# A change to a kernel

A Trainium2 kernel in raw Bass. Each change is traced through the code before it is run; then its result is given, and at the end why.

## The inputs

From the reference program:

~~~python
D_MODEL = 1024
BATCH = 1
SEQ = 256
DEPTH = 1
N_BRANCH = 4
BRANCH_W = D_MODEL // 2
DN_HEADS = 4
DN_DK = BRANCH_W // DN_HEADS
DN_DV = BRANCH_W // DN_HEADS
DN_CHUNK = 64
CONV_W = 4
GM_GROUPS = 4
GM_CH = BRANCH_W // GM_GROUPS
GM_CHUNK = 128
SW_HEADS = 8
SW_KV_HEADS = 2
SW_HD = BRANCH_W // SW_HEADS
SW_WINDOW = 128
SW_BLOCK = 128
MEM_LEN = 256
XM_HEADS = 4
XM_HD = BRANCH_W // XM_HEADS
EPS = 1e-6
NEG_INF = -1e30
IN_SPLITS = [
    3 * BRANCH_W,
    BRANCH_W,
    DN_HEADS,
    DN_HEADS,
    2 * BRANCH_W,
    BRANCH_W,
    SW_HEADS * SW_HD,
    SW_KV_HEADS * SW_HD,
    SW_KV_HEADS * SW_HD,
    BRANCH_W,
    XM_HEADS * XM_HD,
    BRANCH_W,
    N_BRANCH * D_MODEL,
]
D_IN = sum(IN_SPLITS)
DEPTH_2 = 2
N_MIXERS = 2
RMS_EPS = 1e-6
FFN_HIDDEN = 2816
Q_BLOCK = 128
NEG = -1e30
MLA_HEADS = 16
MLA_Q_LORA = 384
MLA_KV_LORA = 256
MLA_NOPE = 64
MLA_ROPE = 32
MLA_V = 64
ROPE_THETA = 10000.0
NSA_HEADS = 16
NSA_GROUPS = 4
NSA_QK = 64
NSA_V = 64
def setup_inputs(seed=0):
    out = dict(first_inputs(seed))
    for name, value in second_inputs(seed + 1).items():
        if name != "x":
            out[name + "_2"] = value
    return out
def setup_inputs(seed=0):
    import zlib
    import numpy as np
    out = dict(_drawn_inputs(seed))
    spreads = {}
    factors = {'norm_mem': 5.956,
     'sinks': 6.086,
     'ffn_norm_a_2': 8.0,
     'mix_norm_2': 8.0,
     'ffn_norm_b_2': 8.0,
     'final_norm_2': 32.648,
     'mla_q_norm_2': 8.0,
     'mla_kv_norm_2': 8.0,
     'nsa_cmp_pos_k_2': 22.44,
     'nsa_cmp_pos_v_2': 30.912,
     'rel_bias_2': 4.884}
    for name, (base, spread) in spreads.items():
        noise = np.random.default_rng([zlib.crc32(name.encode()), seed]).standard_normal(out[name].shape)
        drawn = base * np.exp(spread * noise) if base else spread * noise
        out[name] = __import__('jax').numpy.asarray(drawn.astype(out[name].dtype))
    for name, factor in factors.items():
        out[name] = (out[name] * factor).astype(out[name].dtype)
    return out
~~~

## The kernel

This version passes the check below. Parts that the changes do not touch are left out, as marked.

~~~python
import numpy as np
from contextlib import ExitStack
import concourse.bass as bass
from concourse import mybir
F32 = mybir.dt.float32
F32R = mybir.dt.float32r
ALU = mybir.AluOpType
ACT = mybir.ActivationFunctionType
AX = mybir.AxisListType
P = 128
S = 256
TT = S // P
D = 1024
KC = D // P
# ... lines 15 to 17 left out
EPS = 1e-6
# ... lines 19 to 63 left out
GATE_AND_UP = {f"f{f}{part}{i}" for f in range(4) for part in "gu" for i in range(FT)}
# ... lines 65 to 122 left out
def lay_out(a):
# ... lines 124 to 126 left out
    def narrow(w, c0, n):
        return cols(np.concatenate([w[:, c0:c0 + n], np.zeros((D, P - n), np.float32)], axis=1), 0, P)
# ... lines 129 to 156 left out
    for n in range(NBR):
        for h in range(2):
            for g in range(2):
                put(f"gate{n}{h}{g}", cols(w_in[512 * g:512 * g + 512], o_g + D * n + 512 * h, 512))
# ... lines 161 to 165 left out
    for f in range(4):
        ab, l = "ab"[f % 2], f // 2
        g, u, d = (a[f"ffn_{ab}_w_{x}_2"][l] for x in ("gate", "up", "down"))
        for i in range(FT):
            put(f"f{f}g{i}", cols(g, CW * i))
            put(f"f{f}u{i}", cols(u, CW * i))
            put(f"f{f}d{i}", cols(d[CW * i:CW * (i + 1)], 0, D))
# ... lines 173 to 175 left out
    last = np.concatenate([win_m[:, 512:640], np.zeros((D, 64), np.float32), rope, rope[:, 16:],
# ... lines 177 to 184 left out
    put("uk", cols(np.ascontiguousarray(kv[:, :, 0]).reshape(MLA_KVL, D), 0, D))
    put("uv", cols(np.ascontiguousarray(kv[:, :, 1]).reshape(MLA_KVL, D), 0, D))
    for n, name in enumerate(("nkc", "nvc", "nks", "nvs", "nkw", "nvw")):
        put(name, cols(win_n, D + CW * n))
# ... lines 189 to 204 left out
    tok = lambda v: v[0].reshape(TT, P, D).transpose(1, 0, 2)
# ... lines 206 to 209 left out
    arrays = {
# ... lines 211 to 213 left out
        "post": np.broadcast_to(a["norm_post"][0], (P, D)),
        "final": np.broadcast_to(a["final_norm_2"], (P, D)),
# ... lines 216 to 220 left out
def build(nc, A, out):
    ctx = ExitStack()
    with ctx:
# ... lines 224 to 230 left out
        x = sb("x", [P, TT, D])
        xs = sb("xs", [P, TT, D])
# ... lines 233 to 238 left out
        SCR = 14336
# ... lines 240 to 248 left out
        scr = sb("scr", [P, SCR])
# ... lines 250 to 286 left out
        at_buf = carve(scr, [("s", 1024), ("p", 1024)])
        at_s = [at_buf["s"][:, 0:512], at_buf["s"][:, 512:1024], xs[:, 0, 0:512]]
        at_p = [at_buf["p"][:, 512 * i:512 * i + 512] for i in range(2)]
        xm = carve(scr, [("k", 1024), ("v", 1040), ("q", 1024), ("z", 1024), ("y", 1024)], 2048)
        sw = carve(scr, [("v", 272), ("k", 1024), ("q", 2048), ("z", 1024), ("y", 1024)], 7184)
        gm = carve(scr, [("u", 1024), ("z", 1024), ("v", 1024), ("w", 512), ("wt", 512), ("sq", 1024)], 2048)
        dn = carve(scr, [("cin", 3120), ("cact", 3072), ("tok", 3072), ("kb", 1024), ("rw", 512),
                         ("kt", 1024), ("qt", 1024), ("qgt", 512), ("kd", 512)])
        mg = carve(scr, [("sg", 2048), ("prod", 2048), ("m", 2048), ("o", 2048), ("post", 1024)])
        ff = carve(scr, [("sg", 512), ("h", 512), ("g", 512), ("u", 512)])
        ml = carve(scr, [("buf", 2048), ("q", 4096), ("k", 4096), ("y", 2048), ("v1", 1040)])
# ... lines 298 to 300 left out
        mlb = carve(scr, [("sq", 1280), ("rows", 512)])
        ch_ = yth.rearrange("p n k s -> p (n k) s")[:, 4:9]
        cl_ = ytl.rearrange("p n k s -> p (n k) s")[:, 0:5]
        ns = carve(scr, [("q", 2048), ("qs", 4096), ("ks", 2048), ("bias", 4096), ("xk", 1280),
# ... lines 305 to 311 left out
        def s_(name):
            if name not in sems:
                sems[name] = ctx.enter_context(nc.semaphore(name))
            return sems[name]
        raw_here = [s_(f"raw_here{i}") for i in range(SLOTS)]
        w_high, w_low, w_used = s_("w_high"), s_("w_low"), s_("w_used")
        bank_done = [s_("bank_done0"), s_("bank_done1")]
# ... lines 319 to 362 left out
        class Chain:
            def __init__(self, eng, name):
                self.eng, self.sem, self.n = eng, s_(name), 0
# ... lines 366 to 375 left out
        TURNS = {
            "mem": (xs, 8, "mem") + NTM, "pre": (xs, 8, "pre", nth, ntl),
# ... lines 378 to 388 left out
        turned, turn_high, turn_low = s_("turned"), s_("turn_high"), s_("turn_low")
# ... lines 390 to 404 left out
        def act_turn(act, name, banks=slice(None)):
            _, _, gain, high_, _ = TURNS[name]
            for b, count, chunks in turn_banks(name)[banks]:
# ... lines 408 to 411 left out
                else:
                    for c in chunks:
                        at = 256 * (c - 2 * b)
                        last = nc.scalar.activation(high_[:, c, :], ps[b][:, at:at + 256], ACT.Copy,
                                                    scale=vcol(gain, c))
# ... lines 417 to 434 left out
        x_ready = s_("x_ready")
        UPDATES = ["post", "ffn0", "mla", "ffn1", "ffn2", "nsa", "ffn3"]
        NORM_OF = {"f0": "post", "mx0": "ffn0", "f1": "mla", "f2": "ffn1", "mx1": "ffn2", "f3": "nsa",
                   "final": "ffn3"}
        PARTS = 4
        def updated(name, part=PARTS - 1):
            return PARTS * UPDATES.index(name) + part + 1
        def by_rows(name):
            return NORM_OF[name].startswith("ffn")
        NORMS = ["mem", "pre", "post", "f0", "mx0", "f1", "f2", "mx1", "f3", "final"]
        SCALED = ["pre"]
        LATE = ["f0", "mx0", "f1", "f2", "mx1", "f3"]
        SPREAD = ["mem", "f0", "f1", "f2", "mx1", "f3"]
        norm_src = {"mem": scr[:, 0:TT * D].rearrange("p (t c) -> p t c", t=TT)}
        norm_ss = {n: tiny(TT) for n in NORMS}
        norm_ms = {n: tiny(TT) for n in NORMS}
        norm_rs = {n: tiny(TT) for n in NORMS}
        half_rs = {f"f{f}": tiny(TT) for f in range(4)}
        half_root = s_("half_root")
        power = tiny(16)
        one_col = tiny(1)
        mark_col = tiny(1)
        MEAN = D ** -0.5
        part_mean = {"post": tiny(TT * 2), "final": tiny(TT * 2)}
        squared, final_squared = s_("squared"), 4
        norm_sum, norm_root, norm_scaled = (s_(n) for n in ("norm_sum", "norm_root", "norm_scaled"))
        def act_norm(act, name, tiles=range(TT)):
            src = norm_src.get(name, x)
            for t in tiles:
# ... lines 464 to 467 left out
                if name in NORM_OF:
                    act.wait_ge(x_ready, updated(NORM_OF[name], 2 * t + 1 if name == "f0" else 2 + t))
                nc.scalar.activation(xs[:, t, :], src[:, t, :], ACT.Square,
                                     accum_out=norm_ss[name][:, t:t + 1]).then_inc(norm_sum, 1)
        def pool_norm(pool, ch, name, tiles=range(TT)):
            n = NORMS.index(name)
            for t in tiles:
                pool.wait_ge(norm_sum, TT * n + t + 1)
                ch.link(nc.gpsimd.tensor_scalar(norm_ms[name][:, t:t + 1], norm_ss[name][:, t:t + 1], 1.0 / D, EPS,
                                                ALU.mult, ALU.add))
                nc.gpsimd.tensor_tensor(norm_rs[name][:, t:t + 1], norm_ms[name][:, t:t + 1], power[:, 0:1],
                                        ALU.pow).then_inc(norm_root, 1)
        def pool_both_norms(pool, ch, name):
            n = NORMS.index(name)
            pool.wait_ge(norm_sum, TT * n + TT)
            ch.link(nc.gpsimd.tensor_scalar(norm_ms[name], norm_ss[name], 1.0 / D, EPS, ALU.mult, ALU.add))
            nc.gpsimd.tensor_tensor(norm_rs[name], norm_ms[name], power[:, 0:TT], ALU.pow).then_inc(norm_root, TT)
        def pool_first_part(pool, ch, name, t, count):
            pool.wait_ge(squared, count)
            part = part_mean[name][:, 2 * t:2 * t + 1]
            ch.mark(nc.gpsimd.tensor_scalar(part, part, 1.0, EPS, ALU.mult, ALU.add))
        def pool_last_part(pool, ch, name, t, count):
            at = TT * NORMS.index(name) + t + 1
            ch.join()
            pool.wait_ge(squared, count)
            nc.gpsimd.tensor_tensor(norm_ms[name][:, t:t + 1], part_mean[name][:, 2 * t:2 * t + 1],
                                    part_mean[name][:, 2 * t + 1:2 * t + 2], ALU.add).then_inc(norm_sum, 1)
            pool.wait_ge(norm_sum, at)
            nc.gpsimd.tensor_tensor(norm_rs[name][:, t:t + 1], norm_ms[name][:, t:t + 1], power[:, 0:1], ALU.pow)\
                .then_inc(norm_root, 1)
        def root_here(eng, name, t=TT - 1):
            eng.wait_ge(norm_root, TT * NORMS.index(name) + t + 1)
        def dve_norm(dve, name):
            src = norm_src.get(name, x)
            for t in range(TT):
                root_here(dve, name, t)
                nc.vector.tensor_scalar(xs[:, t, :], src[:, t, :], norm_rs[name][:, t:t + 1], None, ALU.mult)\
                    .then_inc(norm_scaled, 1)
        def pe_norm(pe, name):
            n = SCALED.index(name)
            for t in range(TT):
                pe.wait_ge(norm_scaled, TT * n + t + 1)
                for b, _, chunks in turn_banks(name):
                    for c in chunks:
                        at = 256 * (c - 2 * b) + P * t
                        last = nc.tensor.transpose(ps[b][:, at:at + P], xs[:, t, P * c:P * c + P], ident)
# ... lines 514 to 516 left out
        late_turned, late_high, late_low, late_spread, late_root = (
            s_("late_" + n) for n in ("turned", "high", "low", "spread", "root"))
        root_row = scr[:, SCR - 256:SCR]
# ... lines 520 to 522 left out
        def late_at(name, chunk):
            return KC * LATE.index(name) + chunk + 1
        def pair_at(name, chunk):
            return PARTS * LATE.index(name) + chunk // 2 + 1
        def pe_late_turn(pe, name, t, chunks, part):
            pe.wait_ge(x_ready, updated(NORM_OF[name], part))
# ... lines 529 to 532 left out
        def act_late_turn(act, name, chunks):
            for c in chunks:
                if c % 2 == 0:
                    act.wait_ge(late_turned, pair_at(name, c))
                ins = nc.scalar.activation(nth[:, c, :], late_bank(name, c), ACT.Copy, scale=vcol(LATE_GAIN[name], c))
# ... lines 538 to 545 left out
        def pool_late_root(pool, ch, name):
# ... lines 547 to 550 left out
            if name in half_rs:
                root_here(pool, name)
                nc.gpsimd.tensor_scalar(half_rs[name], norm_rs[name], 0.5, 1.0, ALU.mult, ALU.mult).then_inc(half_root, 1)
# ... lines 554 to 557 left out
        def pe_late_root(pe, name):
            root_here(pe, name)
            if name in LATE:
                pe.wait_ge(late_low, late_at(name, KC - 1))
            for t in range(TT):
                last = nc.tensor.transpose(root_bank(name)[:, P * t:P * t + P], across(norm_rs[name][:, t:t + 1]), ident)
            last.then_inc(late_spread, 1)
        def act_late_root(act, name):
            n = SPREAD.index(name)
            act.wait_ge(late_spread, n + 1)
            nc.scalar.activation(root_row[:, :], root_bank(name)[:, 0:S], ACT.Copy).then_inc(late_root, 1)
        def root_row_here(eng, name):
            eng.wait_ge(late_root, SPREAD.index(name) + 1)
# ... lines 571 to 610 left out
        def pe_plain(pe, name, kind, after=None, acts=NT_):
# ... lines 612 to 632 left out
        half_done = s_("half_done")
        def half_here(eng, name):
            eng.wait_ge(half_done, HALVES.index(name) + 1)
# ... lines 636 to 711 left out
        for h in range(XM_H):
            UNITS.append(dict(products=[(xm["q"][:, S * h:S * h + S], xm["k"][:, S * h:S * h + S])],
                              v=[v[:, h, :] for v in xm_v], d=P, causal=False, mask=None, scale=P ** -0.5))
        for h in range(SW_H):
            kv = h // (SW_H // SW_KV)
            UNITS.append(dict(products=[(sw_qs[:, h, :], k[:, kv, :]) for k in sw_ks],
                              v=[v[:, kv, :] for v in sw_v_], d=64, causal=True, mask=window, scale=SW_D ** -0.5))
        for h in range(MLA_H):
            UNITS.append(dict(products=[(r3(ml["q"], MLA_H)[:, h, :], r3(ml["k"], MLA_H)[:, h, :])],
                              v=[v[:, h, :] for v in ml_v_], d=64, causal=True, mask=causal, scale=None))
        for kk, vv in (("ks", "vs"), ("kw", "vw")):
            for h in range(NSA_H):
                g = h // NSA_R
                UNITS.append(dict(products=[(ns_qs[:, h, :], k[:, g, :]) for k in ns_ks[kk]],
                                  v=[v[:, g, :] for v in ns_v[vv]],
                                  d=64, causal=True, mask=r3(ns["bias"], NSA_H)[:, h, ::-1], scale=NSA_D ** -0.5))
# ... lines 728 to 731 left out
        at_scored, at_max, at_exp, at_turned, at_out, at_read = (
            s_(n) for n in ("at_scored", "at_max", "at_exp", "at_turned", "at_out", "at_read"))
        at_copied = [s_("at_copied0"), s_("at_copied1")]
        at_weighted = s_("at_weighted")
# ... lines 736 to 871 left out
        def act_units(act, first, n, lead, sinks=False, y=None, splits=(), behind={}):
            for a in range(first, first + n + 3):
# ... lines 874 to 877 left out
                if a < first + n:
# ... lines 879 to 889 left out
                    for t in (1, 0):
                        c = cols_of(u, t)
                        last = nc.scalar.activation(at_s[b][:, c], src[:, c], ACT.Exp,
                                                    scale=-1.0 if u["causal"] else u["scale"],
# ... lines 894 to 904 left out
        def dve_scores(dve, ch, a, sinks):
# ... lines 906 to 913 left out
            for t in (1, 0):
                c = cols_of(u, t)
                m = u["mask"] if t == 1 else u["mask"][:, P:2 * P]
                scale = q_negscale[:, t:t + 1] if u["scale"] is None else -u["scale"]
                most = neg_sink[:, a - SW0:a - SW0 + 1] if sinks else 3e38
                last = nc.vector.tensor_tensor_reduce(at_s[b][:, c], ps[a % 2][:, c], m, scale, most, ALU.add, ALU.min,
                                                      at_nm[r][:, t:t + 1])
            last.then_inc(at_max, 1)
        def dve_single_units(dve, ch, first, n, evac, lead, last_loads):
            for a in range(first, first + n + 4):
# ... lines 924 to 935 left out
                if a < first + n:
                    nc.vector.tensor_scalar(at_nm[a % RING], at_mx[a % RING], -UNITS[a]["scale"], None, ALU.mult)\
# ... lines 938 to 940 left out
        def dve_units(dve, ch, first, n, evac, lead, sinks=False, y=None, weigh=None, splits=()):
            for a in range(first, first + n + 5):
# ... lines 943 to 946 left out
                if ready:
# ... lines 948 to 950 left out
                    if sinks:
                        ch.mark(nc.vector.tensor_tensor(by_unit(at_sums[p % 3]), sums, by_unit(at_sinkexp[p % 3]), ALU.add))
# ... lines 953 to 976 left out
        zeroed, mixer_root = s_("zeroed"), s_("mixer_root")
        ZEROED = ["sw_k", "first_ones", "conv", "mla_ones", "xk", "xv", "vc", "cmp", "nsa_ones"]
        MIXERS = ["gm", "dn_in", "dn_out"]
        def zeroed_here(eng, name):
            eng.wait_ge(zeroed, ZEROED.index(name) + 1)
        def mixer_root_here(eng, name):
            eng.wait_ge(mixer_root, MIXERS.index(name) + 1)
        out_written = s_("out_written")
        first_here = [s_(f"first_here{b}") for b in range(3)]
        second_here = s_("second_here")
        first_high, first_low = s_("first_high"), s_("first_low")
        mem_here, ident_here, x_here, row_here = [s_("mem_here0"), s_("mem_here1")], s_("ident_here"), s_("x_here"), \
            s_("row_here")
# ... lines 990 to 995 left out
        sw_turned = s_("sw_turned")
        sw_vt = xm["q"][:, 0:S]
        gm_loaded, gm_sum, gm_vn, gm_wmask, gm_mixed, gm_y, gm_high, gm_low = (
            s_("gm_" + n) for n in ("loaded", "sum", "vn", "wmask", "mixed", "y",
# ... lines 1000 to 1018 left out
        d_kbt = xs[:, 0, :]
        d_level = xs[:, 1, 0:LEVELS * P].rearrange("p (l i) -> p l i", l=LEVELS)
# ... lines 1021 to 1025 left out
        (dn_conv, dn_act, dn_turn, dn_tok, dn_sum, dn_ready, dn_fm, dn_fa, dn_fd, dn_absz,
         dn_exps, dn_g, dn_gcs, dn_gcd, dn_egs, dn_diff, dn_ed, dn_kk, dn_la, dn_lm, dn_p, dn_pc, dn_y,
         dn_t, dn_u, dn_uc, dn_wc, dn_o0, dn_sc, dn_vnd, dn_osum, dn_out,
         dn_level, dn_tap0, dn_bas, dn_back, dn_side, dn_gcr) = (
            s_("dn_" + n) for n in ("conv", "act", "turn", "tok", "sum", "ready", "fm", "fa", "fd",
# ... lines 1031 to 1056 left out
        stack_high, stack_low = s_("stack_high"), s_("stack_low")
# ... lines 1058 to 1079 left out
        def dve_low_keys(keys, n, src, part=slice(None)):
            for (own, to, k), (_, _, high_) in list(zip(key_parts(keys[1], n), key_parts(keys[0], n)))[part]:
                last = nc.vector.tensor_tensor(k[to], src[own], high_[own].bitcast(F32), ALU.subtract)
            return last
        ff_gcross, ff_ucross, ff_gsum, ff_usum, ff_gnorm, ff_gate, ff_h, ff_hhigh, ff_hlow, ff_quarter = (
            s_("ff_" + n) for n in ("gcross", "ucross", "gsum", "usum", "gnorm", "gate", "h", "hhigh", "hlow",
# ... lines 1086 to 1093 left out
        def pe_ffn(pe, f, follow=None):
# ... lines 1095 to 1143 left out
            def down(t, c, i=None, first=False):
                weights_here(pe, t, i)
                pe.wait_ge(ff_hlow, val(c + 1, by(i, 1)))
                w = slot(t, 2, D)
# ... lines 1148 to 1155 left out
            def last_down(t, c):
                weights_here(pe, t)
                pe.wait_ge(ff_hlow, c + 1)
                w = slot(t, 2, D)
# ... lines 1160 to 1245 left out
        def dve_ffn(dve, f, follow=None, tail={}):
            tb = TILE[f"f{f}g0"]
            n0 = FT * f
            def gate_sum(c, i=None):
# ... lines 1250 to 1252 left out
                nc.vector.tensor_tensor(r3(ff["g"], 2), halves(gate_ps)[0], r3(ff["sg"], 2), ALU.add).then_inc(ff_gsum, 1)
# ... lines 1254 to 1256 left out
            def up_sum(c, i=None):
                dve.wait_ge(ff_ucross, val(c + 1, by(i, 1)))
                nc.vector.tensor_tensor(r3(ff["u"], 2), halves(up_ps)[0], r3(ff["u"], 2), ALU.add).then_inc(ff_usum, 1)
# ... lines 1260 to 1269 left out
            def update(q):
# ... lines 1271 to 1276 left out
                nc.vector.scalar_tensor_tensor(out=xo, in0=ps[2 * tt + half][:, :],
                                               scalar=half_rs[f"f{f}"][:, tt:tt + 1], in1=xo, op0=ALU.mult,
                                               op1=ALU.add).then_inc(x_ready, 1)
# ... lines 1280 to 1330 left out
        mg_sig, mg_mul, mg_add, mg_post = (s_("mg_" + n) for n in ("sig", "mul", "add", "post"))
# ... lines 1332 to 1420 left out
        def dve_merge_half(dve, n, half, turned_before=False):
# ... lines 1422 to 1429 left out
            for tt in range(TT):
# ... lines 1431 to 1438 left out
                nc.vector.tensor_tensor(mg["m"][:, c], old, mg["prod"][:, c], ALU.add).then_inc(mg_add, 1)
        (ml_chigh, ml_sum, ml_ms, ml_rs, ml_spread, ml_rows, ml_kvm, ml_kvhigh, ml_kvlow, ml_kr,
         ml_krd, ml_qrd, ml_q, ml_qa, ml_qd, ml_ka, ml_kd, ml_va, ml_vd, ml_v) = (
            s_("ml_" + n) for n in ("chigh", "sum", "ms", "rs", "spread", "rows", "kvm", "kvhigh",
# ... lines 1443 to 1460 left out
        (ns_w1, ns_tbl, ns_line, ns_linec, ns_lined, ns_bias, ns_hid, ns_kc, ns_cmpd, ns_vc,
         ns_cs, ns_cm, ns_ce, ns_posed, ns_ct, ns_ctc, ns_co, ns_cy, ns_pos, ns_gt, ns_gate) = (
            s_("ns_" + n) for n in ("w1", "tbl", "line", "linec", "lined", "bias", "hid", "kc",
                                    "cmpd", "vc", "cs", "cm", "ce", "posed", "ct", "ctc", "co", "cy",
                                    "pos", "gt", "gate"))
        n_gate = tiny(TT * 48)
        n_hid = [tiny(64), tiny(64)]
        n_pos, n_kc = tiny(2), tiny(NSA_G * 2 * NCMP)
        n_mx, n_sum, n_inv, n_cg = (tiny(TT * NSA_H) for _ in range(4))
        n_ag = [tiny(2 * TT) for _ in range(2)]
        kc2 = n_kc.rearrange("p (g two n) -> p g two n", g=NSA_G, two=2)
        w2s = sb("w2s", [P, 2, 64])
        poss = r3(tiny(CMP_L), 2)
        sc = xs[:, 0, :].rearrange("p (t h n) -> p t h n", t=TT, h=NSA_H)
        sct = xs[:, 1, :]
        gate3 = n_gate.rearrange("p (t h b) -> p t h b", t=TT, h=NSA_H)
        xx5 = [r3(ns["xk"], NSA_G + 1), r3(nl["xv"], NSA_G + 1)]
        w1s = nl["w1"].rearrange("p (m j f) -> p m j f", m=2, j=CMP_L // 2)
        vcd = r3(nl["vc"], NSA_G)
        nbias = r3(ns["bias"], NSA_H)
        ny = as3(nl["y"], TT)
# ... lines 1482 to 1488 stand in the diff
        def x_quarter(q):
            return x[:, q // 2, 512 * (q % 2):512 * (q % 2) + 512]
        block = ctx.enter_context(nc.Block())
        @block.sync
        def _(sp):
            sp.dma_start(norm_src["mem"][:, 0, :], A["mem"][:, 0, :]).then_inc(mem_here[0], 16)
            sp.dma_start(norm_src["mem"][:, 1, :], A["mem"][:, 1, :]).then_inc(mem_here[1], 16)
            for b in range(4):
                c = slice(512 * b, 512 * b + 512)
                sp.dma_start(raw[0][:, c], A["stream"][0, :, c]).then_inc(raw_here[0] if b == 3 else first_here[b], 16)
            for b, here in enumerate((second_here, raw_here[1])):
                c = slice(1024 * b, 1024 * b + 1024)
                sp.dma_start(raw[1][:, c], A["stream"][1, :, c]).then_inc(here, 16)
            for t in range(2, SLOTS):
                sp.dma_start(raw[t][:], A["stream"][t]).then_inc(raw_here[t], 16)
            for t in range(SLOTS, 2 * SLOTS):
                sp.wait_ge(w_low, t - SLOTS + 1)
                sp.dma_start(raw[t % SLOTS][:], A["stream"][t]).then_inc(raw_here[t % SLOTS], 16)
                if t == SLOTS:
                    sp.dma_start(x[:, :, :], A["x"]).then_inc(x_here, 16)
                    sp.dma_start(con[:, CON["upto"]:NCON], A["con"][:, CON["upto"]:NCON]).then_inc(row_here, 16)
                    sp.dma_start(row[:], A["row"]).then_inc(row_here, 16)
            def sp_tiles(sp, first, end):
                with sp.Fori(first, end) as i:
                    for c in range(SLOTS):
                        tile = sp.snap(i * SLOTS + c)
                        sp.wait_ge(w_low, i * SLOTS + (c - SLOTS + 1))
                        sp.dma_start(raw[c][:], A["stream"][bass.ds(tile, 1)].rearrange("o p w -> (o p) w"))\
                            .then_inc(raw_here[c], 16)
            def sp_tile(sp, t):
                sp.wait_ge(w_low, t - SLOTS + 1)
                sp.dma_start(raw[t % SLOTS][:], A["stream"][t]).then_inc(raw_here[t % SLOTS], 16)
            def sp_turned_queries(sp):
                sp.wait_ge(ml_qd, 2)
                for j in range(4):
                    for n in range(2):
                        sp.dma_start(mq[64 + 32 * n:96 + 32 * n, 4 * j:4 * j + 4, :], ml_turned[n][32 * j:32 * j + 32])\
                            .then_inc(ml_qrd, 16)
            latent = TILE["uv"] // SLOTS
            sp_tiles(sp, 2, latent)
            for t in range(SLOTS * latent, SLOTS * latent + SLOTS):
                sp_tile(sp, t)
                if t == TILE["uv"]:
                    sp_turned_queries(sp)
# ... lines 1533 to 1542 stand in the diff
            nc.gpsimd.memset(sw["k"], 0.0).then_inc(zeroed, 1)
            ch.mark(nc.gpsimd.memset(power, -0.5))
            ch.link(nc.gpsimd.memset(one_col, 1.0))
            for v in xm_v + sw_v_:
                last = nc.gpsimd.memset(v[:, :, v.shape[2] - 1:v.shape[2]], 1.0)
            last.then_inc(zeroed, 1)
            pool.wait_ge(ident_here, 16)
            pool_late_root(pool, ch, "mem")
            pool_norm(pool, ch, "pre")
            pool.wait_ge(turn_low, turn_done("ym"))
            pool.dma_start(gm["w"], A["spatial"].rearrange("p g q -> p (g q)")).then_inc(gm_loaded, 16)
            pool.dma_start(xs[:, 1, 0:LEVELS * P], A["level"]).then_inc(dn_level, 16)
            pool.wait_ge(gm_sum, TT)
            ch.link(nc.gpsimd.tensor_scalar(gm_ms, gm_ss, 1.0 / BW, EPS, ALU.mult, ALU.add))
            nc.gpsimd.tensor_tensor(gm_rs, gm_ms, power[:, 0:TT], ALU.pow).then_inc(mixer_root, 1)
            pool.wait_ge(gm_low, 1)
            nc.gpsimd.memset(cin[:, :, 0:3], 0.0).then_inc(zeroed, 1)
            pool.wait_ge(dn_sum, 2)
            ch.link(nc.gpsimd.tensor_scalar(d_ms, d_ss, 1.0, EPS, ALU.mult, ALU.add))
            nc.gpsimd.tensor_tensor(d_rs, d_ms, power, ALU.pow).then_inc(mixer_root, 1)
            pool.wait_ge(dn_osum, 1)
            ch.link(nc.gpsimd.tensor_scalar(d_om, d_os, 1.0 / P, EPS, ALU.mult, ALU.add))
            nc.gpsimd.tensor_tensor(d_or, d_om, power[:, 0:PAIRS], ALU.pow).then_inc(mixer_root, 1)
            pool.wait_ge(turn_low, turn_done("ya"))
            pool.dma_start(mg["post"], A["post"]).then_inc(mg_post, 16)
# ... lines 1568 to 1570 left out
            for t in range(TT):
                pool_first_part(pool, ch, "post", t, t + 1)
            for t in range(TT):
                pool_last_part(pool, ch, "post", t, TT + t + 1)
# ... lines 1575 to 1581 left out
            root_here(pool, "mx0")
            pool.wait_ge(ml_ms, 2)
            nc.gpsimd.tensor_tensor(m_rs, m_ms, power[:, 0:4], ALU.pow).then_inc(ml_rs, 1)
# ... lines 1585 to 1589 left out
            pool.wait_ge(x_ready, updated("mla"))
# ... lines 1591 to 1601 left out
            nc.gpsimd.memset(nl["vc"], 0.0).then_inc(zeroed, 1)
            pool_late_root(pool, ch, "f2")
            pool.wait_ge(ns_lined, 16)
            pool.dma_start(nbias, bass.AP(line.tensor, S - P + 1, [[1, P], [2 * S, NSA_H], [1, S]]))\
                .then_inc(ns_bias, 16)
            pool_late_root(pool, ch, "mx1")
            nc.gpsimd.memset(xs[:, 0, :], 0.0).then_inc(zeroed, 1)
            pool.wait_ge(ns_hid, 1)
            for v in ns_v["vs"] + ns_v["vw"]:
                last = nc.gpsimd.memset(v[:, :, NSA_D:NSA_D + 1], 1.0)
            last.then_inc(zeroed, 1)
            pool.wait_ge(ns_cy, 4)
            for q in range(NSA_H):
                pool.wait_ge(at_read, NSA0 + 2 * q + 2)
                if q >= NSA_H // 2:
                    pool.wait_ge(at_weighted, q - NSA_H // 2 + 1)
                yo = pair_of_heads(ny, 2 * q % NSA_H, NSA_D)
# ... lines 1619 to 1627 stand in the diff
                for name in names[1:3]:
                    act_step(act, name)
                act_late_turn(act, norm, range(4))
                act_norm(act, norm, (0,))
                act_step(act, names[3])
                act_late_turn(act, norm, range(4, KC))
                act_norm(act, norm, (1,))
            act.dma_start(con[:, 0:CON["upto"]], A["con"][:, 0:CON["upto"]]).then_inc(ident_here, 16)
            act_norm(act, "mem", (0,))
            act.wait_ge(ident_here, 16)
            for b in range(4):
                c = slice(512 * b, 512 * b + 512)
                act_turn(act, "mem", slice(b, b + 1))
                act.wait_ge(raw_here[0] if b == 3 else first_here[b], 16)
                nc.scalar.activation(high_of(0, c), raw[0][:, c], ACT.Copy).then_inc(w_high if b == 3 else first_high, 1)
            for b in range(2):
                c = slice(1024 * b, 1024 * b + 1024)
# ... lines 1645 to 1653 left out
            act.wait_ge(norm_sum, TT)
# ... lines 1655 to 1658 left out
            root_here(act, "mem")
            for t in range(TT):
# ... lines 1661 to 1665 left out
                bank_read(f"mv{t}", nc.scalar.activation(xm_v[t][:, :, 0:P], r3(pair_bank("mv0", t)[:, :], XM_H), ACT.Copy,
                                                         scale=norm_rs["mem"][:, t:t + 1]))
# ... lines 1668 to 1683 left out
            act_units(act, XM0, XM_H, lambda part: None if part else act_step(act, "swq0"),
# ... lines 1685 to 1698 left out
            act_units(act, SW0, SW_H, lambda part: None, sinks=True)
# ... lines 1700 to 1725 left out
            for j in range(6):
                name = f"dn{j}"
                act_step(act, name)
                if j == 3:
# ... lines 1730 to 1732 left out
                    ch.link(nc.scalar.activation(d_l, d_az, ACT.Exp, scale=-1.0))
# ... lines 1734 to 1737 left out
                for c in (2 * j, 2 * j + 1):
                    last = nc.scalar.activation(cact[:, c, :], cin[:, c, 0:S], ACT.Copy, scale=vcol("conv", c))
# ... lines 1740 to 1808 left out
            def out_squares(pair_, t):
                nc.scalar.activation(xs[:, t, 512 * pair_:512 * pair_ + 512], ps[OUT_BANKS[2 * pair_ + t]][:, :], ACT.Square,
                                     scale=MEAN, accum_out=part_mean["post"][:, 2 * t + pair_:2 * t + pair_ + 1])\
                    .then_inc(squared, 1)
# ... lines 1813 to 1826 left out
            nc.scalar.activation(nt_["line"][0:NSA_H, :], ps[6][0:NSA_H, :], ACT.Copy, scale=NSA_D ** 0.5)\
# ... lines 1828 to 1830 left out
            for j in range(3):
# ... lines 1832 to 1834 left out
                for c in (2 * j, 2 * j + 1):
                    src = bank[:, S * (c % 2):S * (c % 2) + S]
                    if c < 3:
                        nc.scalar.activation(ch_[:, c, :], src, ACT.Copy, scale=vcol("qn", c))
                    elif c < 5:
                        nc.scalar.activation(m_kv[:, c - 3, :], src, ACT.Copy, scale=vcol("kvn", c - 3))
# ... lines 1841 to 1866 left out
            def act_v(part):
                if part:
# ... lines 1869 to 1889 left out
            def act_token_values(name, dst):
                bank = r3(read_bank(act, name), TT)
                for t in range(TT):
                    last = nc.scalar.activation(dst[t][:, :, 0:NSA_D], r3(bank[:, t, :], NSA_G), ACT.Copy,
                                                scale=norm_rs["mx1"][:, t:t + 1])
# ... lines 1895 to 1905 left out
            act_step(act, "nvs")
            act.wait_ge(ns_bias, 16)
            act_keys("nks", ns_ks["ks"])
            for t in range(TT):
                act.wait_ge(ns_cm, t + 1)
                k = min(NCMP, (P * t + P - CMP_L) // CMP_ST + 1)
                nc.scalar.activation(sc[:, t, :, 0:k], sc[:, t, :, 0:k], ACT.Exp, scale=NSA_D ** -0.5)\
                    .then_inc(ns_ce, 1)
            act_token_values("nvs", ns_v["vs"])
            act_step(act, "nkw")
            act_keys("nkw", ns_ks["kw"])
            def act_vw(part):
                if part:
                    act_token_values("nvw", ns_v["vw"])
            act_units(act, NSA0, 2 * NSA_H, act_vw, y="nsy", splits=("nvw", "nsao0"))
            act_added(act, "f3", [f"nsao{j}" for j in range(4)])
            act_ffn(act, 3)
            def final_square(q):
# ... lines 1924 to 1941 stand in the diff
            for b in range(4):
                c = slice(512 * b, 512 * b + 512)
                dve_turn(dve, "mem", slice(b, b + 1))
                if b == 3:
                    dve.wait_ge(w_high, 1)
                else:
                    dve.wait_ge(first_high, b + 1)
                nc.vector.tensor_tensor(low_of(0, c), raw[0][:, c], high_of(0, c).bitcast(F32), ALU.subtract)\
                    .then_inc(w_low if b == 3 else first_low, 1)
            for b in range(2):
                c = slice(1024 * b, 1024 * b + 1024)
                if b:
                    dve.wait_ge(w_high, 2)
                else:
                    dve.wait_ge(first_high, 4)
                nc.vector.tensor_tensor(low_of(1, c), raw[1][:, c], high_of(1, c).bitcast(F32), ALU.subtract)\
                    .then_inc(w_low if b else first_low, 1)
            dve_step(dve, "mk0")
# ... lines 1960 to 1972 left out
            def dve_lead(part, name, z):
                if part == 0:
# ... lines 1975 to 1982 left out
            dve_single_units(dve, ch, XM0, XM_H, xm_evac, lambda part: dve_lead(part, "swq0", ("xmz0", "xmz1")),
# ... lines 1984 to 1997 left out
            def dve_whole_split(part):
                if part == 0:
# ... lines 2000 to 2027 left out
            for b in range(2):
                for t in range(TT):
                    src = ps[1 + b].rearrange("p (g t c) -> p g t c", g=2, t=TT)[:, :, t, :]
                    dst = gm["sq"].rearrange("p (g t c) -> p g t c", g=4, t=TT)[:, 2 * b:2 * b + 2, t, :]
                    ch.mark(nc.vector.tensor_tensor(dst, src, bs[:, 2 * b:2 * b + 2, :], ALU.add))
# ... lines 2033 to 2039 left out
            for j in range(6):
# ... lines 2041 to 2043 left out
                if j == 1:
                    dve.wait_ge(dn_bas, 1)
                    ch.link(nc.vector.tensor_copy(d_ba, ps[3][:, 0:16]))
                    ch.link(nc.vector.tensor_tensor(r3(d_z, TT), r3(d_ba, TT)[:, :, DN_H:2 * DN_H],
                                                    r3(rowof("dtb", PAIRS), TT), ALU.add))
                    nc.vector.scalar_tensor_tensor(out=d_az, in0=d_z, scalar=-1.0, in1=d_z, op0=ALU.mult,
                                                   op1=ALU.max).then_inc(dn_absz, 1)
                if j == 3:
                    dve.wait_ge(dn_exps, 3)
                    ch.link(nc.vector.scalar_tensor_tensor(out=d_sp, in0=d_z, scalar=0.0, in1=d_l, op0=ALU.max,
                                                           op1=ALU.add))
                    nc.vector.scalar_tensor_tensor(out=d_g, in0=d_sp, scalar=-1.0, in1=d_ea, op0=ALU.mult,
                                                           op1=ALU.mult).then_inc(dn_g, 1)
                for tap in range(1, 4):
                    for c in (2 * j, 2 * j + 1):
                        w = vcol("conv", 12 * tap + c)
                        ins = nc.vector.scalar_tensor_tensor(out=cact[:, c, :], in0=cin[:, c, tap:tap + S],
                                                             scalar=w, in1=cact[:, c, :], op0=ALU.mult,
                                                             op1=ALU.add)
# ... lines 2063 to 2078 left out
            nc.vector.tensor_reduce(d_ss[:, 0:8], sqb[:, 0], AX.X, ALU.add).then_inc(dn_sum, 1)
# ... lines 2080 to 2178 left out
            nc.vector.tensor_reduce(d_os, r3(d_P, PAIRS), AX.X, ALU.add).then_inc(dn_osum, 1)
# ... lines 2180 to 2196 left out
            dve.wait_ge(mg_post, 16)
            def out_gain(pair_, t):
                c = slice(512 * pair_, 512 * pair_ + 512)
                dve.wait_ge(squared, TT * pair_ + t + 1)
# ... lines 2201 to 2207 left out
            for t in range(TT):
# ... lines 2209 to 2211 left out
                root_here(dve, "post", t)
                for half in range(2):
                    c = slice(512 * half, 512 * half + 512)
                    nc.vector.scalar_tensor_tensor(out=x[:, t, c], in0=as3(mg["o"], TT)[:, t, c],
                                                   scalar=norm_rs["post"][:, t:t + 1], in1=x[:, t, c],
                                                   op0=ALU.mult, op1=ALU.add).then_inc(x_ready, 1)
# ... lines 2218 to 2238 left out
            ch.mark(nc.vector.tensor_tensor(kr[96:128, 0:S], mrot[96:128, 0, :], mrot[64:96, 1, :], ALU.add))
            dve_step(dve, "uq0")
            root_here(dve, "mx0")
            ch.link(nc.vector.tensor_scalar(m_e, norm_ms["mx0"], EPS, None, ALU.mult))
            dve.wait_ge(ml_sum, 1)
            for n, width in enumerate((MLA_QL, MLA_KVL)):
                c = slice(TT * n, TT * n + TT)
                nc.vector.scalar_tensor_tensor(out=m_ms[:, c], in0=ps[6][:, c], scalar=1.0 / width, in1=m_e,
                                               op0=ALU.mult, op1=ALU.add).then_inc(ml_ms, 1)
# ... lines 2248 to 2278 left out
            def dve_v(part):
                if part == 0:
# ... lines 2281 to 2285 left out
            def add_to_x(norm, names):
                def add(half, t):
# ... lines 2288 to 2292 left out
                    bank_read(names[2 * half + t], nc.vector.tensor_tensor(xo, xo, pair_bank(first_, t)[:, :], ALU.add))
                    wait_bank(dve, names[2 * half + t])
                    nc.vector.tensor_copy(mark_col, one_col).then_inc(x_ready, 1)
                dve_step(dve, names[0])
                add(0, 0)
                dve_step(dve, names[1])
                add(0, 1)
                dve_step(dve, names[2])
                add(1, 0)
                dve_late_turn(dve, norm, range(4))
                add(1, 1)
# ... lines 2304 to 2308 left out
            for m, name in enumerate(("nkc", "nvc")):
                if name == "nkc":
                    root_here(dve, "mx1")
# ... lines 2312 to 2324 left out
            for j in range(4):
# ... lines 2326 to 2331 left out
                if j == 0:
# ... lines 2333 to 2335 left out
                    ch.link(nc.vector.tensor_tensor(n_gt, n_gt, bank[0:48, 0:S], ALU.add))
                    ch.link(nc.vector.tensor_tensor(n_gt, n_gt, bank[64:112, 0:S], ALU.add))
# ... lines 2338 to 2340 left out
            def low_keys(n, keys, part=slice(None)):
                dve.wait_ge(stack_high, STACKED + 4 + 2 + n + 1)
                ins = dve_low_keys(keys, NSA_G, r3(ns["new"], 2), part)
                if part.stop is None:
# ... lines 2345 to 2367 left out
            for t in range(TT):
# ... lines 2369 to 2373 left out
                ch.link(nc.vector.tensor_tensor(st, got[:, t, :, 0:k], bias, ALU.add))
# ... lines 2375 to 2378 left out
            for t in range(TT):
# ... lines 2380 to 2382 left out
                ch.link(nc.vector.tensor_reduce(n_sum[:, c], sc[:, t, :, 0:k], AX.X, ALU.add))
# ... lines 2384 to 2399 left out
                        r3(ps[(2, 3, 6, 7)[n]], 8), bc(n_cg[:, NSA_H * t + h0:NSA_H * t + h0 + 8], 64), ALU.mult)\
                        .then_inc(ns_cy, 1)
            dve.wait_ge(ns_cy, 4)
            dve.wait_ge(ns_bias, 16)
            def nsa_weigh(p, inv):
                q = p - NSA0 // 2
                h, branch = 2 * q % NSA_H, 1 + 2 * q // NSA_H
                return nc.vector.tensor_tensor(by_unit(n_ag[p % 2]), by_unit(inv),
                                               gate3[:, :, h:h + 2, branch].rearrange("p t u -> p u t"), ALU.mult)
            def nsa_evac(p, o, inv):
                q = p - NSA0 // 2
                if q >= 2:
                    dve.wait_ge(at_weighted, q - 1)
                return nc.vector.tensor_tensor(ns_new(q), o, spread(n_ag[p % 2], NSA_D), ALU.mult)
            dve_units(dve, ch, NSA0, 2 * NSA_H, nsa_evac, lambda part: low_keys(1, ns_ks["kw"], (slice(0, 2), slice(2, None))[part]), y="nsy", weigh=nsa_weigh, splits=("nvw",))
            add_to_x("f3", [f"nsao{j}" for j in range(4)])
            def with_gain(t):
# ... lines 2417 to 2431 stand in the diff
                for _ in range(n):
                    nc.tensor.matmul(out_, w, a, start=True, stop=True)
            zeroed_here(pe, "sw_k")
            pe_idle_products(sw["k"][:, 0:P], sw["k"][:, 256:512], 4, ps[6][:, 0:S])
            pe.wait_ge(ident_here, 16)
            for t in range(TT):
                pe.wait_ge(mem_here[t], 16)
                for b, _, chunks in turn_banks("mem"):
                    for c in chunks:
                        at = 256 * (c - 2 * b) + P * t
                        last = nc.tensor.transpose(ps[b][:, at:at + P], norm_src["mem"][:, t, P * c:P * c + P], ident)
                    if t == TT - 1:
                        last.then_inc(turned, 1)
            pe_idle_products(sw["k"][:, 0:P], sw["k"][:, 256:512], 3, ps[6][:, 0:S])
            w, out_ = slot(0, KC, CW), ps[bank_of("mk0")]
            for k in range(KC):
                if k % 2 == 0:
                    pe.wait_ge(turn_low, turn_at["mem"] + k // 2 + 1)
# ... lines 2450 to 2722 left out
            for j in range(3):
                t = TILE[f"uq{j}"]
                weights_here(pe, t)
                for b in range(2):
# ... lines 2727 to 2741 left out
                    if j == b and j < 2:
# ... lines 2743 to 2745 left out
                        else:
                            root_here(pe, "mx0")
                        for tt in range(TT):
                            root = (m_rs[:, TT:2 * TT] if j else norm_rs["mx0"])[:, tt:tt + 1]
                            last = nc.tensor.transpose(pair(ps[7], TT * j + tt), across(root), ident)
# ... lines 2751 to 2757 left out
            for c in range(8):
                last = by_feature(ps[4 + c // 2][:, S * (c % 2):S * (c % 2) + S], slot(t, 2, D), P * c, C_, 2, 3)
# ... lines 2760 to 2765 left out
            def v_part(n, bank):
                return by_token(bank[:, :], slot(TILE["uv"], 2, D), 512 * (n % 2), 512, C_, 2, n // 2, 3)
# ... lines 2768 to 2774 left out
            def rest_of_v(part):
                if part == 0:
# ... lines 2777 to 2839 left out
            for t in range(TT):
# ... lines 2841 to 2843 left out
                for g in range(NSA_G):
                    last = nc.tensor.transpose(pair(ps[t], g), xs[:, 0, 512 * t + P * g:512 * t + P * g + P], ident)
# ... lines 2846 to 2861 left out
            def window_values(part):
                pe_half(pe, "nvw", "T", part)
                if part:
# ... lines 2865 to 2872 left out
def kernel(**inputs):
# ... lines 2874 to 2878 left out
    out = nc.dram_tensor("out", (P, TT, D), F32, kind="ExternalOutput").ap()
# ... lines 2880 to 2882 left out
    return np.ascontiguousarray(np.asarray(y).transpose(1, 0, 2)).reshape(1, S, D)
~~~

## The check

Each version is built for the chip and then run in the instruction-level simulator with its race detector on. The run must end, and the outputs must be finite and agree with the reference within bounds. A version can fail by a data race, a semaphore race, a deadlock, NaN or inf, wrong values, a read of memory that it has not written, or a refusal by the build. The simulator fills memory that was never written with NaN and refuses most reads of bytes that still belong to an earlier tile. The race detector takes semaphore waits and drains, with what follows from them, as order. Queue order serves between TensorE's matmuls and transposes, except in the row-tile case below; on another engine it does not order a compute instruction's write after an earlier compute instruction's read, whatever the distance. It also counts as data races, when nothing orders them, two engines on one PSUM bank and 32-partition quadrant, reads included; two matmuls from different row tiles of one tiling mode into one bank and quadrant; and two Pool instructions in which different Q7 cores both read or both write the same 16 partitions, the cores being counted from each operand's start partition. A wait on an engine's compute instruction covers its earlier compute instructions. Most reads of SBUF or PSUM bytes last written under another tensor's name are refused, padding included.

## Change 1, to the kernel above

~~~diff
--- before.py
+++ after.py
@@ -1482,7 +1482,7 @@
         BIAS_ROWS = BUCKETS + 1
         def ns_new(q):
             return ns["new"][:, S * (q % 2):S * (q % 2) + S].rearrange("p (u t d) -> p u t d", u=2, t=TT)
-        first_scaled, final_weighted = s_("first_scaled"), s_("final_weighted")
+        first_scaled, vector_final, pool_final = s_("first_scaled"), s_("vector_final"), s_("pool_final")
         final_gain = scr[:, 4096:4096 + D]
         def finished(q):
             return scr[:, 6144 + 512 * q:6656 + 512 * q]
@@ -1533,10 +1533,9 @@
             sp_tiles(sp, latent + 1, NT // SLOTS)
             for t in range(NT // SLOTS * SLOTS, NT):
                 sp_tile(sp, t)
-            for t in range(TT):
-                sp.wait_ge(norm_scaled, TT * len(SCALED) + t + 1)
-                sp.dma_start(out[:, t, 512:1024], finished(2 * t + 1)).then_inc(out_written, 16)
-            sp.wait_ge(out_written, 16 * PARTS)
+            sp.wait_ge(norm_scaled, TT * len(SCALED) + 1)
+            sp.dma_start(out[:, 1, 512:1024], finished(3)).then_inc(out_written, 16)
+            sp.wait_ge(out_written, 16 * 3)
         @block.gpsimd
         def _(pool):
             ch = Chain(pool, "pool_chain")
@@ -1619,9 +1618,20 @@
                 nc.gpsimd.tensor_tensor(yo, yo, ns_new(q), ALU.add).then_inc(at_weighted, 1)
             pool_late_root(pool, ch, "f3")
             pool.dma_start(final_gain, A["final"]).then_inc(mg_post, 16)
-            for t in range(TT):
-                pool_first_part(pool, ch, "final", t, final_squared + 2 * t + 1)
-                pool_last_part(pool, ch, "final", t, final_squared + 2 * t + 2)
+            pool_first_part(pool, ch, "final", 0, final_squared + 1)
+            pool_last_part(pool, ch, "final", 0, final_squared + 2)
+            root_here(pool, "final", 0)
+            pool.wait_ge(squared, final_squared + 3)
+            part = part_mean["final"][:, 2:3]
+            nc.gpsimd.tensor_scalar(part, part, 1.0, EPS, ALU.mult, ALU.add).then_inc(pool_final, 1)
+            pool.wait_ge(pool_final, 1)
+            pool.wait_ge(mg_post, 32)
+            pool.wait_ge(x_ready, updated("ffn3", 1))
+            nc.gpsimd.tensor_tensor(finished(1), x_quarter(1), final_gain[:, 512:1024], ALU.mult).then_inc(pool_final, 1)
+            pool.wait_ge(pool_final, 2)
+            pool.wait_ge(vector_final, 3)
+            nc.gpsimd.tensor_tensor(norm_rs["final"][:, 1:2], norm_ms["final"][:, 1:2], power[:, 0:1], ALU.pow)\
+                .then_inc(norm_root, 1)
         @block.scalar
         def _(act):
             def act_added(act, norm, names):
@@ -1924,18 +1934,23 @@
                 act.wait_ge(x_ready, updated("ffn3", q))
                 nc.scalar.activation(xs[:, q // 2, 512 * (q % 2):512 * (q % 2) + 512], x_quarter(q), ACT.Square, scale=MEAN,
                                      accum_out=part_mean["final"][:, q:q + 1]).then_inc(squared, 1)
-            def final_scale(t):
-                act.wait_ge(final_weighted, t + 1)
-                root_here(act, "final", t)
-                nc.scalar.activation(finished(2 * t), finished(2 * t), ACT.Copy, scale=norm_rs["final"][:, t:t + 1])\
-                    .then_inc(first_scaled, 1)
-                act.wait_ge(first_scaled, t + 1)
-                act.dma_start(out[:, t, 0:512], finished(2 * t)).then_inc(out_written, 16)
+            def final_scale(q):
+                return nc.scalar.activation(finished(q), finished(q), ACT.Copy,
+                                            scale=norm_rs["final"][:, q // 2:q // 2 + 1]).then_inc(first_scaled, 1)
             for q in range(3):
                 final_square(q)
+            act.wait_ge(vector_final, 1)
+            root_here(act, "final", 0)
             final_scale(0)
-            final_square(3)
+            act.wait_ge(pool_final, 2)
             final_scale(1)
+            act.wait_ge(first_scaled, 2)
+            act.dma_start(out[:, 0, :], scr[:, 6144:6144 + D]).then_inc(out_written, 16)
+            act.wait_ge(vector_final, 2)
+            root_here(act, "final", 1)
+            final_scale(2)
+            act.wait_ge(first_scaled, 3)
+            act.dma_start(out[:, 1, 0:512], finished(2)).then_inc(out_written, 16)
         @block.vector
         def _(dve):
             ch = Chain(dve, "dve_chain")
@@ -2417,15 +2432,16 @@
                 dve.wait_ge(mg_post, 32)
                 dve.wait_ge(x_ready, updated("ffn3", 2 * t))
                 nc.vector.tensor_tensor(finished(2 * t), x_quarter(2 * t), final_gain[:, 0:512], ALU.mult)\
-                    .then_inc(final_weighted, 1)
-            def with_root(t):
-                root_here(dve, "final", t)
-                nc.vector.scalar_tensor_tensor(out=finished(2 * t + 1), in0=x_quarter(2 * t + 1),
-                                               scalar=norm_rs["final"][:, t:t + 1], in1=final_gain[:, 512:1024],
-                                               op0=ALU.mult, op1=ALU.mult).then_inc(norm_scaled, 1)
+                    .then_inc(vector_final, 1)
             dve_ffn(dve, 3, tail={1: lambda: with_gain(0), 2: lambda: with_gain(1)})
-            for t in range(TT):
-                with_root(t)
+            part, mean, root = part_mean["final"][:, 2:3], norm_ms["final"][:, 1:2], norm_rs["final"][:, 1:2]
+            dve.wait_ge(pool_final, 1)
+            dve.wait_ge(x_ready, updated("ffn3", 3))
+            nc.vector.tensor_tensor_reduce(xs[:, 1, 512:1024], x_quarter(3), x_quarter(3), 1.0 / D, part, ALU.mult, ALU.add,
+                                           mean).then_inc(vector_final, 1)
+            root_here(dve, "final", 1)
+            nc.vector.scalar_tensor_tensor(out=finished(3), in0=x_quarter(3), scalar=root, in1=final_gain[:, 512:1024],
+                                           op0=ALU.mult, op1=ALU.mult).then_inc(norm_scaled, 1)
         @block.tensor
         def _(pe):
             def pe_idle_products(w, a, n, out_):
~~~

### Trace

1. The diff, hunk by hunk.
- Names: `final_weighted` goes; `vector_final` and `pool_final` come (net one more semaphore).
- SP: two stores of the upper halves become one, `out[:, 1, 512:1024]` from `finished(3)`; the last wait is 48, not 64.
- Pool: tile 0 keeps first and last part. EPS is added to `part_mean["final"][:, 2:3]` for tile 1, `finished(1)` is formed as x times gain, then the root is taken from `norm_ms["final"][:, 1:2]`.
- ACT: `final_square(3)` goes; quarters 0, 1 and 2 are scaled; there are two stores, one of 1024 columns.
- DVE: `with_gain` increments `vector_final`; one `tensor_tensor_reduce` gives the tile 1 mean into `norm_ms`, with `xs[:, 1, 512:1024]` as elementwise output; one product makes `finished(3)`.

2. Indices. "final" has index 9 in `NORMS`, so `root_here(…, "final", 0)` waits for 19 and t=1 for 20. `updated("ffn3", q)` is 24+q+1: 25, 26, 27, 28. `squared` stands at 4 after the four `out_squares`, matching `final_squared = 4`; final squares 0, 1, 2 bring 5, 6, 7.

3. Does any wait still need the removed fourth square? The Pool waits are `final_squared + 1`, `+ 2` and `+ 3`, the last being 7, and `for q in range(3)` supplies 7. Column 3 of `part_mean["final"]` is no longer written; the only line reading it was `pool_last_part` with t=1, now removed. No unwritten read results.

4. Pool, tile 0. `pool_first_part` adds EPS to column 0 after 5 and marks the chain. `pool_last_part` joins, waits for 6, sums into `norm_ms[:, 0:1]`, taking `norm_sum` from 18 to 19; it waits for `at` = 18+0+1 = 19, and the power brings `norm_root` to 19. The missing `norm_sum` 20 belonged to the tile 1 call only, and no printed line waits for it.

5. Pool, tile 1. `root_here(pool, "final", 0)` is met by its own increment. After `squared` 7, `nc.gpsimd.tensor_scalar(part, part, 1.0, EPS, ...)` reads and rewrites column 2, last written by ACT's third square. `pool_final` becomes 1. DVE reads that column only after `dve.wait_ge(pool_final, 1)`. Write, rewrite and read are ordered.

6. Is `finished(1)` written too early, now before the root? It is `scr[:, 6656:7168]`. In the `ns` carve, q takes 0 to 2048, qs to 6144, ks to 8192, so the former holder is "ks", written for the NSA keys and read by PE for scores. Pool waits `x_ready` 26, an increment of DVE's update that consumes `ps[2 * tt + half]` from FFN 3's down products, later on PE than the attention. The elided `update` lines hold the PE wait, but the update must read finished PSUM in the version that passes. ACT's earlier key writes lie behind `squared` 7, and DVE's behind `x_ready` 26. The FFN's own `ff` carve ends at 2048, and the gain occupies 4096 to 5120, so neither overlaps.

7. Inputs of that product: `x_quarter(1)` is final at 26. `final_gain[:, 512:1024]` comes by DMA, whose full increment brings `mg_post` from 16 to 32; `pool.wait_ge(mg_post, 32)` precedes the read. The Trainium skill, in its DMA page, makes the full count the sign that all data has landed. All operands are SBUF, so Pool may touch them, and all start at partition 0, so each Q7 core keeps its own partitions.

8. DVE reduction. The attention code calls `tensor_tensor_reduce(at_s, ps, m, scale, most, ALU.add, ALU.min, at_nm)` with a negative scale, then exponentiates with -1.0: elementwise result (in0 op0 in1)*scale, reduction started from `most`, which may be a column (`neg_sink[:, ...]`). Here the start is `part`, the elements are x*x/1024, and the operation is add. ACT's square used `scale=MEAN`, D**-0.5, so column 2 already holds sum(x²)/1024; Pool added EPS once. The mean is quarter 2 + EPS + quarter 3, the same as the old sum. Both tensor inputs are one SBUF region starting at partition 0, so the different-quadrant case does not arise.

9. Is the scratch output `xs[:, 1, 512:1024]` ordered on DVE, where ACT used to write it? ACT last wrote `xs[:, 1, :]` in `act_norm(act, "f3", (1,))`; DVE waits `pool_final` 1, behind `squared` 7, later on ACT. Final squares 0 to 2 cover `xs[:, 0, :]` and `xs[:, 1, 0:512]`, disjoint. NSA reads of `xs` on PE precede FFN 3, behind `x_ready` 28. DVE's own NSA accesses precede ACT's f3 norm, which waited for x updates made later on DVE. Closed.

10. `x_quarter(3)` was written by DVE itself; `dve.wait_ge(x_ready, updated("ffn3", 3))` waits for 28, so the same-engine read is covered. The reduction lifts `vector_final` to 3: `with_gain(0)` gives 1, `with_gain(1)` gives 2. Increments come from DVE alone.

11. Pool waits for `vector_final` 3, reads the mean, writes `norm_rs["final"][:, 1:2]`, and `norm_root` becomes 20. The exponent `power[:, 0:1]` is -0.5. DVE waits for 20 before the scalar `root` is read. `finished(3)` is `scr[:, 7680:8192]`, also old "ks", free by the argument of step 6; `mg_post` 32 was already waited for in `with_gain`. `norm_scaled` becomes 3, two from "pre" plus one.

12. ACT. `vector_final` 1 covers `finished(0)`; root 19 covers `norm_rs[:, 0:1]`. `pool_final` 2 covers `finished(1)`, scaled with column 1//2 = 0. `first_scaled` 2 covers both before `scr[:, 6144:6144 + D]`, that is 6144 to 7168, goes to `out[:, 0, :]`: exactly quarters 0 and 1 in column order. Then `vector_final` 2 and root 20 admit `final_scale(2)` with column 1, and `first_scaled` 3 precedes `out[:, 1, 0:512]`.

13. SP waits for `norm_scaled` at 2*1+1 = 3 and stores `finished(3)`. Output areas: all of tile 0, lower half of tile 1, upper half of tile 1; complete and disjoint. `out_written` gets three times 16 = 48, and `16 * 3` can be met only by all three DMAs.

14. Can a cycle form? ACT's squares need x_ready 25 to 27 alone, and no ACT wait stands before them in the tail. DVE's `with_gain` needs the gain DMA, which Pool issues before its final work. Pool's first new wait on DVE's end is `vector_final` 3, after `pool_final` 1 has been given; DVE needs exactly that 1, then 20. ACT's waits 1, 19, 2, 2, 20 are all supplied by Pool and DVE without ACT's scaling. No cycle. Does the update of quarter 3 need something ACT gave between the scales? Its lines are left out; the diff does not alter them, and ACT's remaining FFN work precedes the squares.

15. Builder matters: the new locals `part`, `mean`, `root` in DVE's function are assigned before use, and nested helpers take `part` as a parameter. `final_weighted` appears in no printed line afterwards. One extra semaphore cannot be weighed against the 256 on the core, of which some are reserved, since the total is left out.

16. Weighing. No fault stands. The riskiest new access is DVE's reduction, reading Pool's `part` and overwriting `xs[:, 1, 512:1024]`; `dve.wait_ge(pool_final, 1)`, standing behind `squared` 7, closes both. Next is Pool's early write of `finished(1)`, closed by `pool.wait_ge(x_ready, updated("ffn3", 1))`. The forecast is that the version passes, with small doubt left for elided update lines and the semaphore total.

Verdict before the run: it passes the check (chance of passing: 91 in 100).

### Result

The version passed the check.

## Why change 1 passed

A near version failed with a semaphore race:

~~~text
SemaphoreRace: DVE (I-9906) increments semaphore 114:norm_sum from 19 to 20 and is not ordered after Pool (I-333)'s wait for it >= 19, which can be met by Pool (I-331) (incremented it to 19) and also by this update: on hardware the wait may pass after either.
~~~

From that version to this one (the hunks that bear on the fault; one other is left out):

~~~diff
--- before.py
+++ after.py
@@ -1483,6 +1483,5 @@
         def ns_new(q):
             return ns["new"][:, S * (q % 2):S * (q % 2) + S].rearrange("p (u t d) -> p u t d", u=2, t=TT)
-        first_scaled, final_weighted, second_weighted = (
-            s_(n) for n in ("first_scaled", "final_weighted", "second_weighted"))
+        first_scaled, vector_final, pool_final = s_("first_scaled"), s_("vector_final"), s_("pool_final")
         final_gain = scr[:, 4096:4096 + D]
         def finished(q):
@@ -1623,10 +1622,14 @@
             pool_last_part(pool, ch, "final", 0, final_squared + 2)
             root_here(pool, "final", 0)
+            pool.wait_ge(squared, final_squared + 3)
+            part = part_mean["final"][:, 2:3]
+            nc.gpsimd.tensor_scalar(part, part, 1.0, EPS, ALU.mult, ALU.add).then_inc(pool_final, 1)
+            pool.wait_ge(pool_final, 1)
             pool.wait_ge(mg_post, 32)
             pool.wait_ge(x_ready, updated("ffn3", 1))
-            nc.gpsimd.tensor_tensor(finished(1), x_quarter(1), final_gain[:, 512:1024], ALU.mult).then_inc(second_weighted, 1)
-            pool.wait_ge(second_weighted, 1)
-            pool.wait_ge(norm_sum, TT * NORMS.index("final") + 2)
-            nc.gpsimd.tensor_scalar(norm_rs["final"][:, 1:2], norm_ms["final"][:, 1:2], EPS, 1.0, ALU.add, ALU.mult)\
+            nc.gpsimd.tensor_tensor(finished(1), x_quarter(1), final_gain[:, 512:1024], ALU.mult).then_inc(pool_final, 1)
+            pool.wait_ge(pool_final, 2)
+            pool.wait_ge(vector_final, 3)
+            nc.gpsimd.tensor_tensor(norm_rs["final"][:, 1:2], norm_ms["final"][:, 1:2], power[:, 0:1], ALU.pow)\
                 .then_inc(norm_root, 1)
         @block.scalar
@@ -2430,11 +2433,11 @@
                 dve.wait_ge(x_ready, updated("ffn3", 2 * t))
                 nc.vector.tensor_tensor(finished(2 * t), x_quarter(2 * t), final_gain[:, 0:512], ALU.mult)\
-                    .then_inc(final_weighted, 1)
+                    .then_inc(vector_final, 1)
             dve_ffn(dve, 3, tail={1: lambda: with_gain(0), 2: lambda: with_gain(1)})
             part, mean, root = part_mean["final"][:, 2:3], norm_ms["final"][:, 1:2], norm_rs["final"][:, 1:2]
-            dve.wait_ge(squared, final_squared + 3)
+            dve.wait_ge(pool_final, 1)
             dve.wait_ge(x_ready, updated("ffn3", 3))
             nc.vector.tensor_tensor_reduce(xs[:, 1, 512:1024], x_quarter(3), x_quarter(3), 1.0 / D, part, ALU.mult, ALU.add,
-                                           mean).then_inc(norm_sum, 1)
+                                           mean).then_inc(vector_final, 1)
             root_here(dve, "final", 1)
             nc.vector.scalar_tensor_tensor(out=finished(3), in0=x_quarter(3), scalar=root, in1=final_gain[:, 512:1024],
~~~

It holds because the tail counts on `vector_final` come from DVE alone, and those on `pool_final` and `norm_sum` from Pool alone. DVE's reduction now ends in `mean).then_inc(vector_final, 1)`. The counts 1 and 2 of that semaphore also come from DVE, through `with_gain`, so Pool's `pool.wait_ge(vector_final, 3)` can be met only by the reduction. `norm_sum` stays with Pool for tile 0: `pool_last_part` raises it from 18 to 19 and waits for 19.

The near version sent the reduction to `norm_sum`, guarded by `dve.wait_ge(squared, final_squared + 3)` and by a wait on `x_ready`, which DVE's own updates raise; neither waits for Pool to pass its wait for 19. ACT's squares give that 7 whether or not Pool has reached its wait for 19. DVE's increment was thus ordered neither after Pool's wait for 19 nor after Pool's increment to 19, which that wait counted. The message names both: Pool I-331 raised it to 19, DVE I-9906 raises it to 20, and Pool I-333 could pass after either. Passing early, Pool could have taken tile 0's root from a `norm_ms` column not yet complete. The rule is that an increment which a wait did not count, and by which it can also be met, must be ordered after that wait or after the increments that it counted.

Moving EPS into column 2 added a second risk: DVE reads `part` while Pool rewrites it. `dve.wait_ge(pool_final, 1)` closes it. Pool gives that 1 only after `root_here(pool, "final", 0)`, so the reduction also comes after the wait for 19.

The trace in hindsight. The forecast was right. Step 10 decided it, counting `vector_final` as 1, 2, 3 with "Increments come from DVE alone". Step 4 kept `norm_sum` at 18 to 19 on Pool, and step 5 ordered the rewrite of column 2 before DVE's read.



The trace did not ask which other engine could meet each tail wait as a question of its own, though its counts answer it for `vector_final`. Steps 6 and 14 rested partly on left-out `update` and FFN lines, and step 15 left the semaphore total open. The simulator pass settles these doubts for the check, not for the chip.

To carry over. When a reduction moves to another engine, check that its completion increment does not go to a semaphore on which the old engine's earlier wait could be met by it, and that an operand the old engine still rewrites is awaited before the new engine reads it.
